# Start-up path and conditioning-vector loads: separate buffers for the modulation tiles, a reordered first normalisation, and resized weight pools

A Trainium2 kernel in Tile, reviewed for correctness before it was run.

## The reference

~~~python
import math
import jax, jax.numpy as jnp
from jax import lax
import numpy as np
D_MODEL = 1024
BATCH = 1
SEQ = 256
DEPTH = 2
N_MIXERS = 4
D_FF = 2816
N_MOD = 9
EPS = 1e-6
Q_BLOCK = 128
GRID_W = 64
POOL_WINDOWS = (2, 4, 8, 16)
N_POOL = len(POOL_WINDOWS)
POOL_GROUP = D_MODEL // N_POOL
DIFF_HEADS = 8
DIFF_HEAD_DIM = D_MODEL // DIFF_HEADS // 2
DIFF_V_DIM = 2 * DIFF_HEAD_DIM
ROPE_THETA = 500000.0
ROT_DIM = DIFF_HEAD_DIM // 4
GQA_HEADS = 8
GQA_KV_HEADS = 2
GQA_HEAD_DIM = D_MODEL // GQA_HEADS
GQA_GROUP = GQA_HEADS // GQA_KV_HEADS
GQA_Q_DIM = GQA_HEADS * GQA_HEAD_DIM
GQA_KV_DIM = GQA_KV_HEADS * GQA_HEAD_DIM
AXIAL_THETA = 10000.0
AXIAL_DIM = GQA_HEAD_DIM // 2
CONV_WIDTH = 3
kernel_name = "hybrid_interleaved_adaln_encoder"
def rms_norm(x, g):
    xf = x.astype(jnp.float32)
    y = xf * lax.rsqrt(jnp.mean(xf * xf, axis=-1, keepdims=True) + EPS)
    return (y * g.astype(jnp.float32)).astype(x.dtype)
def modulate(h, shift, scale):
    return h * (1 + scale) + shift
def swiglu(h, w_gu, w_down):
    g, u = jnp.split(h @ w_gu, 2, axis=-1)
    return (jax.nn.silu(g) * u) @ w_down
def rope_tables(pos, dim, theta):
    inv = 1.0 / (theta ** (jnp.arange(0, dim, 2, dtype=jnp.float32) / dim))
    ang = pos.astype(jnp.float32)[:, None] * inv[None, :]
    return jnp.cos(ang), jnp.sin(ang)
def rope(x, cos, sin):
    half = x.shape[-1] // 2
    xf = x.astype(jnp.float32)
    x1, x2 = xf[..., :half], xf[..., half:]
    c = cos[None, :, None, :]
    s = sin[None, :, None, :]
    return jnp.concatenate([x1 * c - x2 * s, x2 * c + x1 * s], axis=-1).astype(x.dtype)
def sweep_query_blocks(fn, q):
    b, s = q.shape[:2]
    nblk = s // Q_BLOCK
    qb = jnp.moveaxis(q.reshape((b, nblk, Q_BLOCK) + q.shape[2:]), 1, 0)
    out = jnp.moveaxis(lax.map(fn, qb), 0, 1)
    return out.reshape((b, s) + out.shape[3:])
def pool_mixer(h, pool_w, pool_scale):
    b, s, d = h.shape
    cs = jnp.concatenate([jnp.zeros((b, 1, d), jnp.float32),
                          jnp.cumsum(h.astype(jnp.float32), axis=1)], axis=1)
    t = jnp.arange(s)
    diffs = []
    for g, win in enumerate(POOL_WINDOWS):
        lo = jnp.clip(t - win // 2, 0, s)
        hi = jnp.clip(t + win // 2, 0, s)
        csg = cs[..., g * POOL_GROUP:(g + 1) * POOL_GROUP]
        mean = (jnp.take(csg, hi, axis=1) - jnp.take(csg, lo, axis=1)) / (hi - lo).astype(jnp.float32)[None, :, None]
        diffs.append(mean.astype(h.dtype) - h[..., g * POOL_GROUP:(g + 1) * POOL_GROUP])
    dgrp = jnp.stack(diffs, axis=2)
    y = jnp.einsum('bsgc,gce->bsge', dgrp, pool_w).reshape(b, s, d)
    return y * pool_scale
def diff_attention(h, w_qkv, lam, subln_g, w_o, cos, sin, layer_idx):
    b, s, d = h.shape
    q, k, v = jnp.split(h @ w_qkv, 3, axis=-1)
    q = q.reshape(b, s, 2 * DIFF_HEADS, DIFF_HEAD_DIM)
    k = k.reshape(b, s, 2 * DIFF_HEADS, DIFF_HEAD_DIM)
    v = v.reshape(b, s, DIFF_HEADS, DIFF_V_DIM)
    q = jnp.concatenate([rope(q[..., :ROT_DIM], cos, sin), q[..., ROT_DIM:]], axis=-1)
    k = jnp.concatenate([rope(k[..., :ROT_DIM], cos, sin), k[..., ROT_DIM:]], axis=-1)
    q = (q * DIFF_HEAD_DIM ** -0.5).reshape(b, s, DIFF_HEADS, 2, DIFF_HEAD_DIM)
    k = k.reshape(b, s, DIFF_HEADS, 2, DIFF_HEAD_DIM)
    lam_init = 0.8 - 0.6 * math.exp(-0.3 * layer_idx)
    lf = lam.astype(jnp.float32)
    lam_full = jnp.exp(jnp.sum(lf[0] * lf[1])) - jnp.exp(jnp.sum(lf[2] * lf[3])) + lam_init
    def block(qb):
        sc = jnp.einsum('bqhcd,bkhcd->bhcqk', qb, k, preferred_element_type=jnp.float32)
        p = jax.nn.softmax(sc, axis=-1)
        a = p[:, :, 0] - lam_full * p[:, :, 1]
        return jnp.einsum('bhqk,bkhe->bqhe', a.astype(v.dtype), v)
    o = sweep_query_blocks(block, q)
    o = rms_norm(o, subln_g) * (1 - lam_init)
    return o.reshape(b, s, d) @ w_o
def gqa_axial_attention(h, w_qkv, q_norm_g, k_norm_g, w_o, cos_r, sin_r, cos_c, sin_c):
    b, s, d = h.shape
    qkv = h @ w_qkv
    q = qkv[..., :GQA_Q_DIM].reshape(b, s, GQA_HEADS, GQA_HEAD_DIM)
    k = qkv[..., GQA_Q_DIM:GQA_Q_DIM + GQA_KV_DIM].reshape(b, s, GQA_KV_HEADS, GQA_HEAD_DIM)
    v = qkv[..., GQA_Q_DIM + GQA_KV_DIM:].reshape(b, s, GQA_KV_HEADS, GQA_HEAD_DIM)
    q = rms_norm(q, q_norm_g)
    k = rms_norm(k, k_norm_g)
    def axial(t):
        return jnp.concatenate([rope(t[..., :AXIAL_DIM], cos_r, sin_r),
                                rope(t[..., AXIAL_DIM:], cos_c, sin_c)], axis=-1)
    q = (axial(q) * GQA_HEAD_DIM ** -0.5).reshape(b, s, GQA_KV_HEADS, GQA_GROUP, GQA_HEAD_DIM)
    k = axial(k)
    def block(qb):
        sc = jnp.einsum('bqgrd,bkgd->bgrqk', qb, k, preferred_element_type=jnp.float32)
        p = jax.nn.softmax(sc, axis=-1)
        return jnp.einsum('bgrqk,bkgd->bqgrd', p.astype(v.dtype), v)
    o = sweep_query_blocks(block, q)
    return o.reshape(b, s, d) @ w_o
def short_conv_mixer(h, w_in, w_conv, w_out):
    d = h.shape[-1]
    gb, gc, u = jnp.split(h @ w_in, 3, axis=-1)
    z = gc * u
    zc = lax.conv_general_dilated(z, w_conv[:, None, :], window_strides=(1,),
                                  padding=[((CONV_WIDTH - 1) // 2, (CONV_WIDTH - 1) // 2)],
                                  dimension_numbers=('NWC', 'WIO', 'NWC'),
                                  feature_group_count=d)
    return (gb * zc) @ w_out
def setup_inputs(seed: int = 0) -> dict:
    key = jax.random.key(seed)
    ks = jax.random.split(key, 24)
    def nrm(k, shape, scale):
        return jax.random.normal(k, shape, jnp.float32) * scale
    D = D_MODEL
    return {
        "x": nrm(ks[0], (BATCH, SEQ, D), 1.0),
        "c": nrm(ks[1], (BATCH, D), 1.0),
        "mod_w": nrm(ks[2], (DEPTH, D, N_MOD * D), 0.5 * D ** -0.5),
        "mod_b": nrm(ks[3], (DEPTH, N_MOD * D), 0.02),
        "norm_g": 1.0 + nrm(ks[4], (DEPTH, 3, D), 0.1),
        "ffn_w_gu": nrm(ks[5], (DEPTH, 2, D, 2 * D_FF), D ** -0.5),
        "ffn_w_down": nrm(ks[6], (DEPTH, 2, D_FF, D), D_FF ** -0.5),
        "pool_w": nrm(ks[7], (N_POOL, POOL_GROUP, POOL_GROUP), POOL_GROUP ** -0.5),
        "pool_scale": 1.0 + nrm(ks[8], (D,), 0.1),
        "diff_w_qkv": nrm(ks[9], (D, 3 * D), D ** -0.5),
        "diff_lambda": nrm(ks[10], (4, DIFF_HEAD_DIM), 0.1),
        "diff_subln_g": 1.0 + nrm(ks[11], (DIFF_V_DIM,), 0.1),
        "diff_w_o": nrm(ks[12], (D, D), D ** -0.5),
        "gqa_w_qkv": nrm(ks[13], (D, GQA_Q_DIM + 2 * GQA_KV_DIM), D ** -0.5),
        "gqa_q_norm_g": 1.0 + nrm(ks[14], (GQA_HEAD_DIM,), 0.1),
        "gqa_k_norm_g": 1.0 + nrm(ks[15], (GQA_HEAD_DIM,), 0.1),
        "gqa_w_o": nrm(ks[16], (D, D), D ** -0.5),
        "conv_w_in": nrm(ks[17], (D, 3 * D), D ** -0.5),
        "conv_w": nrm(ks[18], (CONV_WIDTH, D), CONV_WIDTH ** -0.5),
        "conv_w_out": nrm(ks[19], (D, D), D ** -0.5),
        "final_g": 1.0 + nrm(ks[20], (D,), 0.1),
    }
def reference(x, c, mod_w, mod_b, norm_g, ffn_w_gu, ffn_w_down, pool_w, pool_scale,
              diff_w_qkv, diff_lambda, diff_subln_g, diff_w_o,
              gqa_w_qkv, gqa_q_norm_g, gqa_k_norm_g, gqa_w_o,
              conv_w_in, conv_w, conv_w_out, final_g):
    s = x.shape[1]
    t = jnp.arange(s)
    cos1, sin1 = rope_tables(t, ROT_DIM, ROPE_THETA)
    rows = s // GRID_W
    row_pos = jnp.broadcast_to(jnp.arange(rows)[:, None], (rows, GRID_W)).reshape(-1)
    col_pos = jnp.broadcast_to(jnp.arange(GRID_W)[None, :], (rows, GRID_W)).reshape(-1)
    cos_r, sin_r = rope_tables(row_pos, AXIAL_DIM, AXIAL_THETA)
    cos_c, sin_c = rope_tables(col_pos, AXIAL_DIM, AXIAL_THETA)
    c_act = jax.nn.silu(c)
    for i in range(DEPTH):
        mod = (c_act @ mod_w[i] + mod_b[i])[:, None, :]
        sh0, sc0, g0, sh1, sc1, g1, sh2, sc2, g2 = jnp.split(mod, N_MOD, axis=-1)
        h = modulate(rms_norm(x, norm_g[i, 0]), sh0, sc0)
        x = x + 0.5 * g0 * swiglu(h, ffn_w_gu[i, 0], ffn_w_down[i, 0])
        h = modulate(rms_norm(x, norm_g[i, 1]), sh1, sc1)
        kind = i % N_MIXERS
        if kind == 0:
            y = pool_mixer(h, pool_w, pool_scale)
        elif kind == 1:
            y = diff_attention(h, diff_w_qkv, diff_lambda, diff_subln_g, diff_w_o, cos1, sin1, i)
        elif kind == 2:
            y = gqa_axial_attention(h, gqa_w_qkv, gqa_q_norm_g, gqa_k_norm_g, gqa_w_o,
                                    cos_r, sin_r, cos_c, sin_c)
        else:
            y = short_conv_mixer(h, conv_w_in, conv_w, conv_w_out)
        x = x + g1 * y
        h = modulate(rms_norm(x, norm_g[i, 2]), sh2, sc2)
        x = x + 0.5 * g2 * swiglu(h, ffn_w_gu[i, 1], ffn_w_down[i, 1])
    return rms_norm(x, final_g)
_drawn_inputs = setup_inputs
def setup_inputs(seed=0):
    import zlib
    import numpy as np
    out = dict(_drawn_inputs(seed))
    spreads = {}
    factors = {'diff_lambda': 2.956, 'diff_subln_g': 2.836}
    for name, (base, spread) in spreads.items():
        noise = np.random.default_rng([zlib.crc32(name.encode()), seed]).standard_normal(out[name].shape)
        drawn = base * np.exp(spread * noise) if base else spread * noise
        out[name] = __import__('jax').numpy.asarray(drawn.astype(out[name].dtype))
    for name, factor in factors.items():
        out[name] = (out[name] * factor).astype(out[name].dtype)
    return out
~~~

## The kernel before

This version passed the check below.

~~~python
import math
from contextlib import ExitStack
import numpy as np
import concourse.bass as bass
import concourse.tile as tile
from concourse import mybir
from concourse.masks import make_identity
from concourse._compat import with_exitstack
F32 = mybir.dt.float32
F32R = mybir.dt.float32r
I32 = mybir.dt.int32
AF = mybir.ActivationFunctionType
ALU = mybir.AluOpType
AX = mybir.AxisListType
P = 128
D = 1024
KD = D // P
T = 256
NT = T // P
DFF = 2816
KF = DFF // P
EPS = 1e-6
HEADS = 8
WINDOWS = (2, 4, 8, 16)
LAM_INIT = 0.8 - 0.6 * math.exp(-0.3)
UW = 256
RAW_BUFS = 6
SPLIT_BUFS = 7
LOOKAHEAD = 5
U_BUFS = 3
EARLY = 3
def shape_constants():
    t = np.arange(T)
    pool = np.zeros((len(WINDOWS), T, T), np.float64)
    for g, win in enumerate(WINDOWS):
        lo = np.clip(t - win // 2, 0, T)
        hi = np.clip(t + win // 2, 0, T)
        for i in range(T):
            pool[g, lo[i]:hi[i], i] = 1.0 / (hi[i] - lo[i])
            pool[g, i, i] -= 1.0
    pool = pool.astype(np.float32).reshape(len(WINDOWS) * T, T)
    rot = 16
    inv = (np.float32(1.0) / np.float32(500000.0) ** (np.arange(0, rot, 2, dtype=np.float32) / np.float32(rot))).astype(np.float32)
    ang = (t.astype(np.float32)[None, :] * inv[:, None]).astype(np.float32)
    cos, sin = np.cos(ang), np.sin(ang)
    rope = np.stack([np.tile(cos, (16, 1)), np.tile(np.concatenate([-sin, sin]), (8, 1))], axis=1)
    return {"k_pool": pool, "k_rope": np.ascontiguousarray(rope)}
SCHED = "q0 k0 q1 S0 T0 k1 v0 q2 S1 V0 k2 v1 T1 q3 N0 V1 S2 k3 N1 v2 T2 A0 V2 S3 N2 T3 v3 A1 V3 N3 B0 B1 A2 A3 B2 B3"
DOWN_K = [(0, 4), (4, 8), (8, 12), (12, 16), (16, 19), (19, 22)]
def weight_units():
    def block(name, lead, r0, r1, c0, c1):
        return name, (*lead, slice(r0, r1), slice(c0, c1))
    def halves(name, lead, c0):
        yield block(name, lead, 0, 512, c0, c0 + UW)
        yield block(name, lead, 512, 1024, c0, c0 + UW)
    def ffn(i, s):
        first = 0
        if (i, s) == (0, 0):
            first = EARLY
            for k in range(KD):
                for n in range(2):
                    yield block("ffn_w_gu", (i, s), k * P, (k + 1) * P, n * DFF, n * DFF + EARLY * UW)
        for j in range(first, KF // 2):
            for n in range(2):
                yield from halves("ffn_w_gu", (i, s), n * DFF + j * UW)
        for dp in range(D // UW):
            for k0, k1 in DOWN_K:
                yield block("ffn_w_down", (i, s), k0 * P, k1 * P, dp * UW, (dp + 1) * UW)
    yield from ffn(0, 0)
    yield from halves("pool_w", (), 0)
    yield from halves("k_pool", (), 0)
    yield from ffn(0, 1)
    yield from ffn(1, 0)
    for tok in SCHED.split():
        n, u = tok[0], int(tok[1])
        if n in "qkv":
            yield from halves("diff_w_qkv", (), "qkv".index(n) * D + u * UW)
        elif n in "AB":
            half = n == "B"
            yield block("diff_w_o", (), half * 512, (half + 1) * 512, u * UW, (u + 1) * UW)
    yield from ffn(1, 1)
def unit_shape(ix):
    return (ix[-2].stop - ix[-2].start) // P, ix[-1].stop - ix[-1].start
VECTORS = [("modb0", 72), ("ng0", 24), ("pscale", 8), ("modb1", 72), ("ng1", 24), ("fg", 8), ("subln", 1)]
def lay_out(inputs):
    w = {n: np.asarray(inputs[n]) for n in _INS}
    consts = shape_constants()
    head = np.concatenate([np.arange(16, 64), np.arange(0, 16), np.arange(64, P)])
    order = np.concatenate([h * P + head for h in range(2 * HEADS)] + [np.arange(2 * D, 3 * D)])
    w["diff_w_qkv"] = w["diff_w_qkv"][:, order]
    w["pool_w"] = w["pool_w"].reshape(D, UW)
    w["k_pool"] = consts["k_pool"]
    units = []
    for name, ix in weight_units():
        nk, n = unit_shape(ix)
        units.append(w[name][ix].reshape(nk, P, n).transpose(1, 0, 2).reshape(-1))
    small = [w["mod_b"][0], w["norm_g"][0], w["pool_scale"], w["mod_b"][1], w["norm_g"][1], w["final_g"], w["diff_subln_g"]]
    small = np.concatenate([v.reshape(-1, P) for v in small]).T
    return {
        "x": np.ascontiguousarray(w["x"][0].reshape(T, KD, P).transpose(2, 1, 0)),
        "c": np.ascontiguousarray(w["c"]),
        "mod_w": np.ascontiguousarray(w["mod_w"].transpose(0, 2, 1)),
        "small": np.ascontiguousarray(small),
        "weights": np.concatenate(units),
        "diff_lambda": np.ascontiguousarray(w["diff_lambda"]),
        "k_rope": consts["k_rope"],
    }
@with_exitstack
def trunk(ctx: ExitStack, tc: tile.TileContext, x, c, mod_w, small, weights, diff_lambda, k_rope, out):
    nc = tc.nc
    V, S, PE = nc.vector, nc.scalar, nc.tensor
    cpool = ctx.enter_context(tc.tile_pool(name="cpool", bufs=1))
    rawp = ctx.enter_context(tc.tile_pool(name="rawp", bufs=RAW_BUFS))
    hip = ctx.enter_context(tc.tile_pool(name="hip", bufs=SPLIT_BUFS))
    lop = ctx.enter_context(tc.tile_pool(name="lop", bufs=SPLIT_BUFS))
    tmp = ctx.enter_context(tc.tile_pool(name="tmp", bufs=2))
    ps = ctx.enter_context(tc.tile_pool(name="ps", bufs=4, space=bass.MemoryType.PSUM))
    uid = [0]
    def nm(s):
        uid[0] += 1
        return f"{s}_{uid[0]}"
    def const(shape, name, dt=F32):
        return cpool.tile(shape, dt, tag=name, name=name)
    def psum():
        return ps.tile([P, 512], F32, tag="mm", name=nm("mm"), bufs=4)
    def psum2():
        return ps.tile([P, 512], F32, tag="hd", name=nm("hd"), bufs=2)
    def psmall():
        return ps.tile([P, 512], F32, tag="st", name=nm("st"), bufs=2)
    def t1k(n=T, tag="t", bufs=8):
        return tmp.tile([P, n], F32, tag=tag, name=nm(tag), bufs=bufs)
    def tiny(n, dt=F32, tag="tiny", bufs=8):
        return tmp.tile([P, n], dt, tag=tag, name=nm(tag), bufs=bufs)
    def tinyw(n, dt=F32):
        return tiny(n, dt, "tinyw", 8)
    def tinyv(n, dt=F32):
        return tiny(n, dt, "tinyv", 6)
    F = "p a t -> p (a t)"
    def col(v):
        return v.rearrange("p (k o) -> p k o", o=1)
    ident = const([P, P], "ident")
    make_identity(nc, ident)
    ones = const([P, P], "ones")
    V.memset(ones, 1.0)
    pt = psum()
    for _ in range(10):
        PE.matmul(pt[:, :P], ones, ones, start=True, stop=True)
    eps1 = const([P, 1], "eps1")
    V.memset(eps1, 1.0)
    xT = const([P, KD, T], "xT")
    xh = const([P, KD, T + 2], "xh", F32R)
    xl = const([P, KD, T], "xl", F32R)
    hh = const([P, KD, T], "hh", F32R)
    hl = const([P, KD, T], "hl", F32R)
    ahl = const([P, 2, KF, T], "ahl", F32R)
    ah, al = ahl[:, 0], ahl[:, 1]
    cact = const([P, D], "cact")
    nc.scalar.dma_start(cact, c.broadcast_to([P, D]))
    nc.scalar.dma_start(xT, x)
    vec = {}
    vecT = const([P, sum(n for _, n in VECTORS)], "vecT")
    nc.sync.dma_start(vecT, small)
    o = 0
    for name, n in VECTORS:
        vec[name] = vecT[:, o:o + n]
        o += n
    S.activation(cact, cact, AF.Silu)
    mod = [const([P, 72], "mod0"), const([P, 72], "mod1")]
    vecs = {}
    def mod_done(i, p, k0=0, k1=KD):
        n, ks = p // 3, slice(k0, k1)
        cs = slice(p * 8 + k0, p * 8 + k1)
        m = mod[i][:, cs]
        V.tensor_tensor(m, m, vec[f"modb{i}"][:, cs], ALU.add)
        if p % 3 == 0:
            vecs["sh", i, n] = mod[i][:, p * 8:p * 8 + 8]
            return
        key = ("A" if p % 3 == 1 else "G", i, n)
        if key not in vecs:
            vecs[key] = const([P, KD], f"{key[0]}{i}{p}")
        v = vecs[key][:, ks]
        if p % 3 == 1:
            V.scalar_tensor_tensor(v, m, 1.0, vec[f"ng{i}"][:, n * 8 + k0:n * 8 + k1], ALU.add, ALU.mult)
        elif n != 1:
            V.tensor_scalar(v, m, 0.5, None, ALU.mult)
        elif i == 0:
            V.tensor_tensor(v, m, vec["pscale"][:, ks], ALU.mult)
        else:
            V.tensor_copy(v, m)
    def gemv_tile(i, p, k):
        raw = rawp.tile([P, D], F32, tag="raw", name=nm("raw"))
        r0 = (p * KD + k) * P
        nc.sync.dma_start(raw, mod_w[i, r0:r0 + P, :])
        V.scalar_tensor_tensor(raw, raw, 1.0, cact, ALU.mult, ALU.mult, accum_out=mod[i][:, p * KD + k:p * KD + k + 1])
    def gemv_steps(i, p):
        for k in range(KD):
            gemv_tile(i, p, k)
            if k == KD - 1:
                mod_done(i, p)
            yield
    class Background:
        def __init__(self, parts, ticks, skip=0):
            self.steps = [g for part in parts for g in [gemv_steps(*part)] for _ in range(KD)]
            self.n, self.done, self.t, self.ticks, self.skip = len(self.steps), 0, 0, ticks - skip, skip
        def tick(self):
            if self.skip:
                self.skip -= 1
                return
            self.t += 1
            while self.done * self.ticks < self.n * self.t:
                next(self.steps[self.done])
                self.done += 1
    place = [0]
    def split_unit(nk, n):
        raw = rawp.tile([P, 1024], F32, tag="raw", name=nm("raw"))
        hi = hip.tile([P, 1024], F32R, tag="hi", name=nm("hi"))
        lo = lop.tile([P, 1024], F32R, tag="lo", name=nm("lo"))
        w = nk * n
        nc.sync.dma_start(raw[:, :w], weights[place[0]:place[0] + P * w].rearrange("(p f) -> p f", p=P))
        place[0] += P * w
        with tc.high_priority(offset=-400):
            S.activation(hi[:, :w], raw[:, :w], AF.Copy)
            V.tensor_tensor(lo[:, :w], raw[:, :w], hi[:, :w].bitcast(F32), ALU.subtract)
        return hi[:, :w].rearrange("p (k f) -> p k f", k=nk), lo[:, :w].rearrange("p (k f) -> p k f", k=nk)
    srcs = (unit_shape(ix) for _, ix in weight_units())
    ahead = []
    def prefetch(n):
        while len(ahead) < n:
            nxt = next(srcs, None)
            if nxt is None:
                return
            ahead.append(split_unit(*nxt))
    def unit(n=LOOKAHEAD + 1):
        prefetch(n)
        return ahead.pop(0)
    def prod3(o, lh, ll, rh, rl, start, stop, **kw):
        PE.matmul(o, lh, rh, start=start, stop=False, **kw)
        PE.matmul(o, lh, rl, start=False, stop=False, **kw)
        PE.matmul(o, ll, rh, start=False, stop=stop, **kw)
    def split_into(hi, lo, src, scale=None):
        if scale is None:
            S.activation(hi, src, AF.Copy)
            V.tensor_tensor(lo, src, hi.bitcast(F32), ALU.subtract)
        else:
            S.activation(hi, src, AF.Copy, scale=scale)
            V.scalar_tensor_tensor(lo, src, scale, hi.bitcast(F32), ALU.mult, ALU.subtract)
    acc = const([P, T], "acc")
    sq7 = t1k(T, "pk", 1)
    def newton(y, y0, v, t):
        V.tensor_tensor(t, y0, y0, ALU.mult)
        V.scalar_tensor_tensor(t, t, -0.5, v, ALU.mult, ALU.mult)
        V.scalar_tensor_tensor(y, t, 1.5, y0, ALU.add, ALU.mult)
    def rsqrt_small(y, v, tiny=tiny):
        n = v.shape[-1]
        yi = tiny(n, I32)
        V.tensor_scalar(yi, v.bitcast(I32), 1, None, ALU.logical_shift_right)
        V.tensor_scalar(yi, yi, -1.0, float(0x5F3759DF), ALU.mult, ALU.add)
        t = tiny(n)
        y0 = yi.bitcast(F32)
        newton(y, y0, v, t)
        newton(y, y, v, t)
        newton(y, y, v, t)
    def warm(f, after):
        S.activation(tiny(1, tag="warm", bufs=1), after, f, scale=0.0, bias=eps1)
    def norm_of(pt, y):
        v = t1k()
        V.tensor_scalar(v, pt[:, :T], 1.0 / D, EPS, ALU.mult, ALU.add)
        y0 = t1k()
        S.activation(y0, v, AF.Abs_reciprocal_sqrt)
        newton(y, y0, v, t1k())
        return y
    def rstd_rows():
        pt = psmall()
        PE.matmul(pt[:, :T], ones, acc, start=True, stop=True)
        return norm_of(pt, tmp.tile([P, T], F32, tag="rstd", name=nm("rstd"), bufs=1))
    def rstd_cols():
        pt = psmall()
        for q in range(NT):
            PE.matmul(pt[:, q:q + 1], acc[:, q * P:(q + 1) * P], ones[:, 0:1], start=True, stop=True)
        v = tiny(NT)
        V.tensor_scalar(v, pt[:, :NT], 1.0 / D, EPS, ALU.mult, ALU.add)
        y = tmp.tile([P, NT], F32, tag="rstdc", name=nm("rstdc"), bufs=2)
        y0 = tiny(NT)
        S.activation(y0, v, AF.Abs_reciprocal_sqrt)
        newton(y, y0, v, tiny(NT))
        return y
    def residual(js, psrcs, g, a=None):
        with tc.high_priority(offset=-100):
            for j, psrc in zip(js, psrcs):
                V.scalar_tensor_tensor(xT[:, j, :], psrc, g[:, j:j + 1], xT[:, j, :], ALU.mult, ALU.add)
                if a is not None:
                    split_into(xh[:, j, :T], xl[:, j, :], xT[:, j, :], a[:, j:j + 1])
    def squares(js):
        for j in js:
            if j == 0:
                S.activation(acc, xT[:, j, :], AF.Square)
            else:
                sq = t1k()
                S.activation(sq, xT[:, j, :], AF.Square)
                V.tensor_tensor(acc, acc, sq, ALU.add)
    def shift_cols(b):
        S.activation(xh[:, :, T:T + 1], col(b), AF.Copy)
        V.tensor_tensor(xh[:, :, T + 1:T + 2], col(b), xh[:, :, T:T + 1].bitcast(F32), ALU.subtract)
    def normalise(js, rstd, a, b):
        with tc.high_priority(offset=100):
            for j in js:
                t = t1k()
                first = V.scalar_tensor_tensor(t, xT[:, j, :], a[:, j:j + 1], rstd, ALU.mult, ALU.mult)
                second = S.activation(hh[:, j, :], t, AF.Identity, bias=b[:, j:j + 1])
                V.scalar_tensor_tensor(hl[:, j, :], t, b[:, j:j + 1], hh[:, j, :].bitcast(F32), ALU.add, ALU.subtract)
        return first.ins, second.ins
    def mm_deferred(os_):
        for half in range(2):
            hi, lo = unit()
            for m, o in enumerate(os_):
                cs = slice(m * P, (m + 1) * P)
                for kk in range(4):
                    k = half * 4 + kk
                    PE.matmul(o[:, :T + 2], hi[:, kk, cs], xh[:, k, :], start=(k == 0), stop=False)
                    PE.matmul(o[:, :T], hi[:, kk, cs], xl[:, k, :], start=False, stop=False)
                    PE.matmul(o[:, :T + 2], lo[:, kk, cs], xh[:, k, :], start=False, stop=(k == KD - 1))
    def pair3(pt, m, lh, ll, rh, rl, first, last):
        prod3(pt[:, m * T:(m + 1) * T], lh, ll, rh, rl, first and m == 0, last and m == 1, skip_group_check=True)
    def mm_half(pt, half, rh, rl, *ahead_):
        hi, lo = unit(*ahead_)
        for m in range(2):
            cs = slice(m * P, (m + 1) * P)
            for kk in range(4):
                k = half * 4 + kk
                pair3(pt, m, hi[:, kk, cs], lo[:, kk, cs], rh[:, k, :], rl[:, k, :], k == 0, k == KD - 1)
    def mm_rows(pt, rh, rl):
        for half in range(2):
            mm_half(pt, half, rh, rl)
    def shift_of(o):
        t = tiny(1)
        V.tensor_reduce(t, o[:, T:T + 2], AX.X, ALU.add)
        return t
    nlam = const([P, 1], "nlam")
    subs = const([P, 1], "subs")
    def attention_consts():
        rope = tmp.tile([P, 2 * T], F32, tag="rope", name="rope", bufs=1).rearrange("p (a t) -> p a t", a=2)
        vecs["rope"] = rope
        nc.sync.dma_start(rope, k_rope)
        lt = t1k()
        nc.sync.dma_start(lt, diff_lambda.rearrange("a b -> (a b)").rearrange("(o n) -> o n", o=1).broadcast_to([P, 256]))
        pr = t1k(P).rearrange("p (a c) -> p a c", a=2)
        lv = lt.rearrange("p (a b c) -> p a b c", a=2, b=2)
        V.tensor_tensor(pr, lv[:, :, 0, :], lv[:, :, 1, :], ALU.mult)
        s2 = tiny(2)
        V.tensor_reduce(s2, pr, AX.X, ALU.add)
        e2 = tiny(2)
        S.activation(e2, s2, AF.Exp)
        V.scalar_tensor_tensor(nlam, e2[:, 1:2], -LAM_INIT, e2[:, 0:1], ALU.add, ALU.subtract)
        V.tensor_scalar(subs, vec["subln"], 1.0 - LAM_INIT, None, ALU.mult)
    def ffn(i, s, ndef, nxt, parts_up, parts_down, early=()):
        n3 = 0 if s == 0 else 2
        if ndef:
            b = vecs["sh", i, n3]
            shift_cols(b)
            rstd = rstd_rows()
        back = Background(parts_up, KF // 2, ndef + len(early) // 2)
        for j in range(KF // 2):
            if (i, s, j) == (1, 0, 6):
                attention_consts()
            if j >= ndef:
                w = t1k(1024, "qk", 2)
                if j < len(early) // 2:
                    pg = early[2 * j]
                else:
                    pg = psum()
                    mm_rows(pg, hh, hl)
                S.activation(w[:, :512], pg, AF.Silu)
                if j < len(early) // 2:
                    pu = early[2 * j + 1]
                else:
                    pu = psum2() if j % 2 else psum()
                    mm_rows(pu, hh, hl)
                V.tensor_tensor(w[:, 512:], pu, w[:, :512], ALU.mult)
                fs = slice(2 * j, 2 * j + 2)
                split_into(ah[:, fs, :].rearrange(F), al[:, fs, :].rearrange(F), w[:, 512:])
                back.tick()
                continue
            pg = [psum(), psum()]
            alloc = psum2 if j % 2 else psum
            pu = [alloc(), alloc()]
            sg = [t1k(), t1k()]
            mm_deferred(pg)
            for m in range(2):
                cg = shift_of(pg[m])
                tg = t1k()
                V.tensor_tensor(tg, pg[m][:, :T], rstd, ALU.mult)
                S.activation(sg[m], tg, AF.Silu, bias=cg)
            mm_deferred(pu)
            for m in range(2):
                f = 2 * j + m
                a = t1k()
                cu = shift_of(pu[m])
                tu = t1k()
                V.tensor_tensor(tu, pu[m][:, :T], rstd, ALU.mult)
                V.scalar_tensor_tensor(a, tu, cu, sg[m], ALU.add, ALU.mult)
                split_into(ah[:, f, :], al[:, f, :], a)
            n = KD // ndef
            normalise(range(j * n, j * n + n), rstd, vecs["A", i, n3], b)
            back.tick()
        back = Background(parts_down, 24)
        warm(AF.Abs_reciprocal_sqrt, al[:, KF - 1, 0:1].bitcast(F32))
        g = vecs["G", i, n3]
        a = vecs[nxt] if nxt else None
        for dp in range(D // UW):
            po = psum()
            last = dp == D // UW - 1 and (i, s) == (1, 1)
            units = [(k0, k1, unit()) for k0, k1 in DOWN_K] if last else [(k0, k1, None) for k0, k1 in DOWN_K]
            js = (2 * dp, 2 * dp + 1)
            for ms in ((0,), (1,)) if last else ((0, 1),):
                for k0, k1, w in units:
                    hi, lo = w or unit()
                    for m in ms:
                        cs = slice(m * P, (m + 1) * P)
                        for k in range(k0, k1):
                            pair3(po, m, hi[:, k - k0, cs], lo[:, k - k0, cs], ah[:, k, :], al[:, k, :], k == 0, k == KF - 1)
                    if ms[0] == 0:
                        back.tick()
                if nxt or not last or ms[0] == 0:
                    residual([js[m] for m in ms], [po[:, m * T:(m + 1) * T] for m in ms], g, a)
                    squares([js[m] for m in ms])
                else:
                    residual([js[1]], [po[:, T:]], g)
                    S.activation(sq7, xT[:, js[1], :], AF.Square)
    def pool_mixer(nxt):
        b = vecs["sh", 0, 1]
        pw = [unit(), unit()]
        pm = [unit(), unit()]
        bb = col(b).broadcast_to([P, KD, P])
        S.activation(hh[:, :, 0:P], bb, AF.Copy)
        V.tensor_tensor(hl[:, :, 0:P], bb, hh[:, :, 0:P].bitcast(F32), ALU.subtract)
        rstd = rstd_cols()
        def group(pt, g, q, lh, ll):
            for k in range(2):
                kk = 2 * g + k
                wh, wl = pw[kk // 4]
                prod3(pt, lh[:, kk, q * P:(q + 1) * P], ll[:, kk, q * P:(q + 1) * P], wh[:, kk % 4, :], wl[:, kk % 4, :],
                      k == 0, k == 1)
        pz = [psum() for _ in range(4)]
        cb = []
        def zs(g):
            for q in range(NT):
                group(pz[g][:, q * UW:(q + 1) * UW], g, q, xh, xl)
        zs(0)
        for g in range(4):
            if g % 2 == 0:
                pt = psum2()
            group(pt[:, (g % 2) * UW:(g % 2 + 1) * UW], g, 0, hh, hl)
            if g % 2:
                cbt = t1k(512, *(("u", U_BUFS) if g < 2 else ("rope", 1)))
                S.activation(cbt, pt, AF.Copy)
                cb += [cbt[:, 0:UW], cbt[:, UW:]]
        for g in range(1, 4):
            zs(g)
        for g in range(4):
          if g % 2 == 0:
              zz = t1k(1024, "u", U_BUFS)
          z = zz[:, g % 2 * 512:(g % 2 + 1) * 512]
          for q in range(NT):
              qs = slice(q * UW, (q + 1) * UW)
              V.scalar_tensor_tensor(z[:, qs], pz[g][:, qs], rstd[:, q:q + 1], cb[g], ALU.mult, ALU.add)
          split_into(ah[:, 2 * g:2 * g + 2, :].rearrange(F), al[:, 2 * g:2 * g + 2, :].rearrange(F), z)
        for g in range(4):
            pt = psum() if g % 2 else psum2()
            for m in range(2):
                for q in range(NT):
                    prod3(pt[:, m * T:(m + 1) * T], ah[:, 2 * g + q, m * P:(m + 1) * P], al[:, 2 * g + q, m * P:(m + 1) * P],
                          pm[g // 2][0][:, 2 * (g % 2) + q, :], pm[g // 2][1][:, 2 * (g % 2) + q, :], q == 0, q == NT - 1)
                residual([2 * g + m], [pt[:, m * T:(m + 1) * T]], vecs["G", 0, 1], vecs[nxt])
        squares(range(KD))
    SWAP = list(range(8, 16)) + list(range(0, 8)) + list(range(24, 32)) + list(range(16, 24))
    ROT = slice(48, 80)
    def rotate(wk):
        pk = tmp.tile([P, T], F32, tag="pk", name=nm("pk"), bufs=1)
        for b_ in range(4):
            nc.sync.dma_start(pk[b_ * 32:b_ * 32 + 32, :], wk[ROT, b_ * T:(b_ + 1) * T])
        sw = t1k()
        V.stream_shuffle(sw, pk, SWAP)
        V.tensor_tensor(pk, pk, vecs["rope"][:, 0, :], ALU.mult)
        V.tensor_tensor(sw, sw, vecs["rope"][:, 1, :], ALU.mult)
        V.tensor_tensor(pk, pk, sw, ALU.add)
        for b_ in range(4):
            nc.sync.dma_start(wk[ROT, b_ * T:(b_ + 1) * T], pk[b_ * 32:b_ * 32 + 32, :])
    def head_weights(h, wk, st):
        qk = wk.rearrange("p (a t) -> p a t", a=2)
        s0 = 2 * (h % 4) if h >= 2 else 12 + 2 * h
        qh, ql = (xh[:, s0:s0 + 2, :T], xl[:, s0:s0 + 2, :]) if h >= 2 else (ah[:, s0:s0 + 2, :], al[:, s0:s0 + 2, :])
        with tc.high_priority(offset=100):
            split_into(qh, ql, qk)
        sc = [psum2(), psum2()]
        mx = tinyw(4)
        prs = [slice(c2 * 64, c2 * 64 + 64) for c2 in range(2)]
        for q in range(NT):
            qs = slice(q * P, (q + 1) * P)
            for n, (l, r) in enumerate(((qh, qh), (qh, ql), (ql, qh))):
                for c2, pr in enumerate(prs):
                    PE.matmul(sc[c2][:, q * T:(q + 1) * T], l[pr, 0, qs], r[pr, 1, :], start=(n == 0), stop=(n == 2))
        with tc.high_priority(offset=100):
            for c2 in range(2):
                V.tensor_reduce(mx[:, 2 * c2:2 * c2 + 2], sc[c2].rearrange("p (q t) -> p q t", q=2), AX.X, ALU.max, negate=True)
        with tc.high_priority(offset=100):
            den = tinyw(4)
            pe = t1k(1024, "u", U_BUFS)
            pe = [pe[:, :512], pe[:, 512:]]
            for c2 in range(2):
                for q in range(NT):
                    j = 2 * c2 + q
                    S.activation(pe[c2][:, q * T:(q + 1) * T], sc[c2][:, q * T:(q + 1) * T], AF.Exp,
                                 bias=mx[:, j:j + 1], accum_out=den[:, j:j + 1])
            r = tinyw(2)
            V.reciprocal(r, den[:, 2:4])
            kap = tinyw(2)
            V.scalar_tensor_tensor(kap, r, nlam, den[:, 0:2], ALU.mult, ALU.mult)
            a = pe[1]
            for q in range(NT):
                sl = slice(q * T, (q + 1) * T)
                V.scalar_tensor_tensor(a[:, sl], a[:, sl], kap[:, q:q + 1], pe[0][:, sl], ALU.mult, ALU.add)
            V.scalar_tensor_tensor(st["eps"][:, 2 * (h % 2):2 * (h % 2) + 2], den[:, 0:2], EPS, den[:, 0:2], ALU.mult, ALU.mult)
        return a
    def head_turn(h, a):
        pt = psmall()
        for q in range(NT):
            for k in range(NT):
                PE.transpose(pt[:, k * T + q * P:k * T + (q + 1) * P], a[:, q * T + k * P:q * T + (k + 1) * P], ident)
        s0 = 16 + 2 * (h % 3)
        ath, atl = (b_[:, s0:s0 + 2, :].rearrange(F) for b_ in (ah, al))
        split_into(ath, atl, pt)
        return ath, atl
    def pair_values(u, st):
        ss = tinyv(4)
        st["o"] = []
        for m in range(2):
            po = psmall()
            ath, atl = st["at", m]
            for q in range(NT):
                for k in range(NT):
                    s_ = slice(k * T + q * P, k * T + (q + 1) * P)
                    vhl = ahl[:, :, u * 2 + k, m * P:(m + 1) * P]
                    for n, at in enumerate((ath, atl)):
                        PE.matmul(po[:, q * T:(q + 1) * T].rearrange("p (n d) -> p n d", n=2), at[:, s_], vhl,
                                  start=(k + n == 0), stop=(k + n == NT))
            with tc.high_priority(offset=300):
                o = t1k(T, "o", 2)
                pv = po.rearrange("p (q n d) -> p q n d", q=2, n=2)
                ov = o.rearrange("p (q d) -> p q d", q=2)
                S.activation(ov, pv[:, :, 0, :], AF.Copy)
                V.tensor_tensor(ov, ov, pv[:, :, 1, :], ALU.add)
                st["o"].append(o)
                for q in range(NT):
                    S.activation(tmp.tile([P, P], F32, tag="o2", name=nm("o2"), bufs=1), o[:, q * P:(q + 1) * P], AF.Square,
                                 accum_out=ss[:, 2 * m + q:2 * m + q + 1])
        with tc.high_priority(offset=300):
            v = tinyv(4)
            V.scalar_tensor_tensor(v, ss, 1.0 / P, st["eps"], ALU.mult, ALU.add)
            st["y"] = y = tinyv(4)
            rsqrt_small(y, v, tinyv)
            for m in range(2):
                for q in range(NT):
                    o = st["o"][m][:, q * P:(q + 1) * P]
                    S.activation(o, o, AF.Copy, scale=y[:, 2 * m + q:2 * m + q + 1])
    def pair_turn(u, st):
        pt = psmall()
        for m in range(2):
            for q in range(NT):
                PE.transpose(pt[:, m * T + q * P:m * T + (q + 1) * P], st["o"][m][:, q * P:(q + 1) * P], ident)
        j = 8 + 2 * u
        with tc.high_priority(offset=100):
            split_into(ah[:, j:j + 2, :].rearrange(F), al[:, j:j + 2, :].rearrange(F), pt, subs)
    def attention(nxt):
        b = vecs["sh", 1, 1]
        shift_cols(b)
        rstd = rstd_rows()
        work = {}
        def qk_unit(n, u):
            if n == 0:
                work[u] = t1k(1024, "qk", 2)
            dst = work[u].rearrange("p (m n t) -> p n m t", m=2, n=2)[:, n]
            scale = 0.125 if n == 0 else 1.0
            if u < 2:
                os_ = [psum(), psum()]
                mm_deferred(os_)
                for m, o in enumerate(os_):
                    cc = shift_of(o)
                    t = t1k()
                    V.tensor_tensor(t, o[:, :T], rstd, ALU.mult)
                    if n == 0:
                        c8 = tiny(1)
                        V.tensor_scalar(c8, cc, scale, None, ALU.mult)
                        cc = c8
                    S.activation(dst[:, m], t, AF.Identity, bias=cc, scale=scale)
            else:
                pt = psum()
                mm_rows(pt, hh, hl)
                S.activation(dst, pt.rearrange("p (m t) -> p m t", m=2), AF.Copy, scale=scale)
            if n == 1:
                with tc.high_priority(offset=300):
                    rotate(work[u])
        def v_unit(u):
            pt = psum()
            for half in range(2):
                hi, lo = unit()
                for q in range(NT):
                    qs = slice(q * P, (q + 1) * P)
                    for kk in range(4):
                        k = half * 4 + kk
                        pair3(pt, q, hh[:, k, qs], hl[:, k, qs], hi[:, kk, :], lo[:, kk, :], k == 0, k == KD - 1)
            split_into(ah[:, 2 * u:2 * u + 2, :].rearrange(F), al[:, 2 * u:2 * u + 2, :].rearrange(F), pt)
        pairs = [{} for _ in range(HEADS // 2)]
        os_ = []
        for tok in SCHED.split():
            n, u = tok[0], int(tok[1])
            st = pairs[u]
            if n == "S":
                st["eps"] = tinyv(4)
                for m in range(2):
                    st["a", m] = head_weights(2 * u + m, work[u][:, m * 512:(m + 1) * 512], st)
            elif n == "T":
                for m in range(2):
                    st["at", m] = head_turn(2 * u + m, st["a", m])
            elif n == "V":
                pair_values(u, st)
            elif n == "N":
                pair_turn(u, st)
            elif n == "v":
                v_unit(u)
            elif n in "AB":
                if n == "A":
                    os_.append(psum())
                hi, lo = unit()
                for m in range(2):
                    for kk in range(4):
                        k = 4 * (n == "B") + kk
                        cs = slice(m * P, (m + 1) * P)
                        pair3(os_[u], m, hi[:, kk, cs], lo[:, kk, cs], ah[:, 8 + k, :], al[:, 8 + k, :], k == 0, k == KD - 1)
                if n == "B":
                    js = (2 * u, 2 * u + 1)
                    residual(js, [os_[u][:, m * T:(m + 1) * T] for m in range(2)], vecs["G", 1, 1], vecs[nxt])
                    squares(js)
            else:
                qk_unit("qk".index(n), u)
                if u < 2:
                    j = 4 * u + 2 * (n == "k")
                    normalise((j, j + 1), rstd, vecs["A", 1, 1], b)
    with tc.high_priority(offset=1000):
        pt = psmall()
        for half in range(2):
            sq = t1k(1024, "qk", 2)
            S.activation(sq, xT[:, 4 * half:4 * half + 4, :].rearrange(F), AF.Square)
            for k in range(4):
                PE.matmul(pt[:, :T], ones, sq[:, k * T:(k + 1) * T], start=(half + k == 0), stop=(half + k == 4))
        rstd = norm_of(pt, t1k(T, "pk", 1))
    early = [psum2(), psum2()] + [psum() for _ in range(2 * EARLY - 2)]
    def scale_and_shift(k):
        for p in (1, 0):
            gemv_tile(0, p, k)
            mod_done(0, p, k, k + 1)
        return normalise([k], rstd, vecs["A", 0, 0], mod[0][:, 0:8])
    on_v, on_s = scale_and_shift(0)
    for k in range(KD):
        with tc.issue_after(on_v), tc.issue_after(on_s):
            prefetch(2)
            if k < KD - 1:
                on_v, on_s = scale_and_shift(k + 1)
        for h in range(2):
            hi, lo = ahead.pop(0)
            for j in range(EARLY):
                for m in range(2):
                    cs = slice(j * UW + m * P, j * UW + (m + 1) * P)
                    pair3(early[2 * j + h], m, hi[:, 0, cs], lo[:, 0, cs], hh[:, k, :], hl[:, k, :], k == 0, k == KD - 1)
    ffn(0, 0, 0, ("A", 0, 1), [(0, 2), (0, 4), (0, 3), (0, 5)], [(0, 7), (0, 6)], early)
    pool_mixer(("A", 0, 2))
    ffn(0, 1, 2, ("A", 1, 0), [(0, 8), (1, 1)], [(1, 0), (1, 4)])
    ffn(1, 0, 2, ("A", 1, 1), [(1, 2), (1, 3), (1, 5)], [(1, 7), (1, 6)])
    attention(("A", 1, 2))
    ffn(1, 1, 2, None, [(1, 8)], [])
    fg = vec["fg"]
    x7 = t1k()
    V.tensor_scalar(x7, xT[:, KD - 1, :], fg[:, KD - 1:KD], None, ALU.mult)
    pt = psmall()
    for q in range(NT):
        qs = slice(q * P, (q + 1) * P)
        PE.matmul(pt[:, q:q + 1], acc[:, qs], ones[:, 0:1], start=True, stop=False)
        PE.matmul(pt[:, q:q + 1], sq7[:, qs], ones[:, 0:1], start=False, stop=True)
    v, rc = tiny(NT), tiny(NT)
    V.tensor_scalar(v, pt[:, :NT], 1.0 / D, EPS, ALU.mult, ALU.add)
    y0 = tiny(NT)
    S.activation(y0, v, AF.Abs_reciprocal_sqrt)
    newton(rc, y0, v, tiny(NT))
    for half in range(2):
        for q in range(NT):
            pt = psum()
            for k in range(4):
                j = half * 4 + k
                if q == 0 and j < KD - 1:
                    S.activation(xT[:, j, :], xT[:, j, :], AF.Copy, scale=fg[:, j:j + 1])
                xj = xT[:, j, :] if j < KD - 1 else x7
                PE.transpose(pt[:, k * P:(k + 1) * P], xj[:, q * P:(q + 1) * P], ident)
            if q == 0:
                ott = t1k(1024, "u", U_BUFS)
            ot = ott[:, q * 512:(q + 1) * 512]
            if q == 0:
                V.tensor_scalar(ot, pt, rc[:, q:q + 1], None, ALU.mult)
            else:
                S.activation(ot, pt, AF.Copy, scale=rc[:, q:q + 1])
            nc.sync.dma_start(out[0, q * P:(q + 1) * P, half * 512:(half + 1) * 512], ot)
_INS = ["x", "c", "mod_w", "mod_b", "norm_g", "ffn_w_gu", "ffn_w_down", "pool_w", "pool_scale", "diff_w_qkv",
        "diff_lambda", "diff_subln_g", "diff_w_o", "final_g"]
_OUTS = [((1, T, D), "float32")]
def kernel(**inputs):
    import concourse.bacc as _bacc
    from concourse.bass_utils import run_bass_kernel_spmd as _run
    nc = _bacc.Bacc("TRN2", target_bir_lowering=False, num_devices=1)
    feeds = lay_out(inputs)
    arrays, args = {}, []
    for name, a in feeds.items():
        arrays[f"in_{name}_dram"] = a
        args.append(nc.dram_tensor(f"in_{name}_dram", a.shape, mybir.dt.from_np(a.dtype), kind="ExternalInput").ap())
    for i, (shape, dtype) in enumerate(_OUTS):
        args.append(nc.dram_tensor(f"out_{i}_dram", shape, mybir.dt.from_np(np.dtype(dtype)), kind="ExternalOutput").ap())
    with tile.TileContext(nc) as tc:
        trunk(tc, *args)
    r = _run(nc, [arrays], core_ids=[0])
    return r.results[0]["out_0_dram"]
~~~

## The change

The change shortens the start of the kernel and smooths the background modulation GEMV. Modulation rows get their own three-deep `cond` buffers and are loaded ahead in one fixed order, so they no longer take slots from the weight stream. Steps of that GEMV are now spread over two ticks per FFN column block. The first layer's normalised input is built as `x * rstd` once, then scaled and shifted per 128-channel block on ScalarE with bias and gain folded in ahead, while extra dummy matmuls and early table loads keep TensorE and ScalarE ready.

~~~diff
--- before.py
+++ after.py
@@ -23,13 +23,15 @@
 HEADS = 8
 WINDOWS = (2, 4, 8, 16)
 LAM_INIT = 0.8 - 0.6 * math.exp(-0.3)
 UW = 256
-RAW_BUFS = 6
-SPLIT_BUFS = 7
-LOOKAHEAD = 5
+RAW_BUFS = 5
+SPLIT_BUFS = 6
+LOOKAHEAD = 4
+COND_BUFS = 3
 U_BUFS = 3
 EARLY = 3
+WARM = 12
 def shape_constants():
     t = np.arange(T)
     pool = np.zeros((len(WINDOWS), T, T), np.float64)
     for g, win in enumerate(WINDOWS):
@@ -80,8 +82,11 @@
             yield block("diff_w_o", (), half * 512, (half + 1) * 512, u * UW, (u + 1) * UW)
     yield from ffn(1, 1)
 def unit_shape(ix):
     return (ix[-2].stop - ix[-2].start) // P, ix[-1].stop - ix[-1].start
+UP = [[(0, 2), (0, 4), (0, 3), (0, 5)], [(0, 8), (1, 1)], [(1, 2), (1, 3), (1, 5)], [(1, 8)]]
+DOWN = [[(0, 7), (0, 6)], [(1, 0), (1, 4)], [(1, 7), (1, 6)], []]
+PARTS = [part for up, down in zip(UP, DOWN) for part in up + down]
 VECTORS = [("modb0", 72), ("ng0", 24), ("pscale", 8), ("modb1", 72), ("ng1", 24), ("fg", 8), ("subln", 1)]
 def lay_out(inputs):
     w = {n: np.asarray(inputs[n]) for n in _INS}
     consts = shape_constants()
@@ -142,9 +147,9 @@
     make_identity(nc, ident)
     ones = const([P, P], "ones")
     V.memset(ones, 1.0)
     pt = psum()
-    for _ in range(10):
+    for _ in range(WARM):
         PE.matmul(pt[:, :P], ones, ones, start=True, stop=True)
     eps1 = const([P, 1], "eps1")
     V.memset(eps1, 1.0)
     xT = const([P, KD, T], "xT")
@@ -153,49 +158,66 @@
     hh = const([P, KD, T], "hh", F32R)
     hl = const([P, KD, T], "hl", F32R)
     ahl = const([P, 2, KF, T], "ahl", F32R)
     ah, al = ahl[:, 0], ahl[:, 1]
+    def warm(f, after):
+        S.activation(tiny(1, tag="warm", bufs=1), after, f, scale=0.0, bias=eps1)
     cact = const([P, D], "cact")
-    nc.scalar.dma_start(cact, c.broadcast_to([P, D]))
-    nc.scalar.dma_start(xT, x)
+    for half in range(2):
+        hs = slice(half * KD // 2, (half + 1) * KD // 2)
+        nc.sync.dma_start(xT[:, hs, :], x[:, hs, :])
+    nc.sync.dma_start(cact, c.broadcast_to([P, D]))
     vec = {}
     vecT = const([P, sum(n for _, n in VECTORS)], "vecT")
-    nc.sync.dma_start(vecT, small)
+    nc.scalar.dma_start(vecT, small)
     o = 0
     for name, n in VECTORS:
         vec[name] = vecT[:, o:o + n]
         o += n
-    S.activation(cact, cact, AF.Silu)
+    warm(AF.Silu, eps1)
+    with tc.high_priority(offset=1000):
+        S.activation(cact, cact, AF.Silu)
+    warm(AF.Abs_reciprocal_sqrt, cact[:, 0:1])
     mod = [const([P, 72], "mod0"), const([P, 72], "mod1")]
     vecs = {}
-    def mod_done(i, p, k0=0, k1=KD):
-        n, ks = p // 3, slice(k0, k1)
-        cs = slice(p * 8 + k0, p * 8 + k1)
+    def mod_done(i, p):
+        n = p // 3
+        cs = slice(p * 8, p * 8 + 8)
         m = mod[i][:, cs]
         V.tensor_tensor(m, m, vec[f"modb{i}"][:, cs], ALU.add)
         if p % 3 == 0:
             vecs["sh", i, n] = mod[i][:, p * 8:p * 8 + 8]
             return
         key = ("A" if p % 3 == 1 else "G", i, n)
-        if key not in vecs:
-            vecs[key] = const([P, KD], f"{key[0]}{i}{p}")
-        v = vecs[key][:, ks]
+        v = vecs[key] = const([P, KD], f"{key[0]}{i}{p}")
         if p % 3 == 1:
-            V.scalar_tensor_tensor(v, m, 1.0, vec[f"ng{i}"][:, n * 8 + k0:n * 8 + k1], ALU.add, ALU.mult)
+            V.scalar_tensor_tensor(v, m, 1.0, vec[f"ng{i}"][:, n * 8:n * 8 + 8], ALU.add, ALU.mult)
         elif n != 1:
             V.tensor_scalar(v, m, 0.5, None, ALU.mult)
         elif i == 0:
-            V.tensor_tensor(v, m, vec["pscale"][:, ks], ALU.mult)
+            V.tensor_tensor(v, m, vec["pscale"], ALU.mult)
         else:
             V.tensor_copy(v, m)
-    def gemv_tile(i, p, k):
-        raw = rawp.tile([P, D], F32, tag="raw", name=nm("raw"))
-        r0 = (p * KD + k) * P
-        nc.sync.dma_start(raw, mod_w[i, r0:r0 + P, :])
-        V.scalar_tensor_tensor(raw, raw, 1.0, cact, ALU.mult, ALU.mult, accum_out=mod[i][:, p * KD + k:p * KD + k + 1])
+    tiles = iter([(0, p, k) for k in range(KD) for p in (1, 0)] + [(*part, k) for part in PARTS for k in range(KD)])
+    loaded = []
+    def gemv_load(n):
+        while len(loaded) < n:
+            nxt = next(tiles, None)
+            if nxt is None:
+                return
+            i, p, k = nxt
+            raw = rawp.tile([P, D], F32, tag="cond", name=nm("cond"), bufs=COND_BUFS)
+            r0 = (p * KD + k) * P
+            nc.sync.dma_start(raw, mod_w[i, r0:r0 + P, :])
+            loaded.append((nxt, raw))
+    def gemv_tile(i, p, k, out, ahead_=COND_BUFS):
+        gemv_load(ahead_)
+        which, raw = loaded.pop(0)
+        assert which == (i, p, k)
+        return V.scalar_tensor_tensor(raw, raw, 1.0, cact, ALU.mult, ALU.mult, accum_out=out)
     def gemv_steps(i, p):
         for k in range(KD):
-            gemv_tile(i, p, k)
+            gemv_tile(i, p, k, mod[i][:, p * KD + k:p * KD + k + 1])
             if k == KD - 1:
                 mod_done(i, p)
             yield
     class Background:
@@ -259,10 +281,8 @@
         y0 = yi.bitcast(F32)
         newton(y, y0, v, t)
         newton(y, y, v, t)
         newton(y, y, v, t)
-    def warm(f, after):
-        S.activation(tiny(1, tag="warm", bufs=1), after, f, scale=0.0, bias=eps1)
     def norm_of(pt, y):
         v = t1k()
         V.tensor_scalar(v, pt[:, :T], 1.0 / D, EPS, ALU.mult, ALU.add)
         y0 = t1k()
@@ -304,12 +324,11 @@
     def normalise(js, rstd, a, b):
         with tc.high_priority(offset=100):
             for j in js:
                 t = t1k()
-                first = V.scalar_tensor_tensor(t, xT[:, j, :], a[:, j:j + 1], rstd, ALU.mult, ALU.mult)
-                second = S.activation(hh[:, j, :], t, AF.Identity, bias=b[:, j:j + 1])
+                V.scalar_tensor_tensor(t, xT[:, j, :], a[:, j:j + 1], rstd, ALU.mult, ALU.mult)
+                S.activation(hh[:, j, :], t, AF.Identity, bias=b[:, j:j + 1])
                 V.scalar_tensor_tensor(hl[:, j, :], t, b[:, j:j + 1], hh[:, j, :].bitcast(F32), ALU.add, ALU.subtract)
-        return first.ins, second.ins
     def mm_deferred(os_):
         for half in range(2):
             hi, lo = unit()
             for m, o in enumerate(os_):
@@ -357,9 +376,9 @@
         if ndef:
             b = vecs["sh", i, n3]
             shift_cols(b)
             rstd = rstd_rows()
-        back = Background(parts_up, KF // 2, ndef + len(early) // 2)
+        back = Background(parts_up, KF, 2 * ndef + len(early))
         for j in range(KF // 2):
             if (i, s, j) == (1, 0, 6):
                 attention_consts()
             if j >= ndef:
@@ -368,8 +387,9 @@
                     pg = early[2 * j]
                 else:
                     pg = psum()
                     mm_rows(pg, hh, hl)
+                back.tick()
                 S.activation(w[:, :512], pg, AF.Silu)
                 if j < len(early) // 2:
                     pu = early[2 * j + 1]
                 else:
@@ -400,8 +420,9 @@
                 V.scalar_tensor_tensor(a, tu, cu, sg[m], ALU.add, ALU.mult)
                 split_into(ah[:, f, :], al[:, f, :], a)
             n = KD // ndef
             normalise(range(j * n, j * n + n), rstd, vecs["A", i, n3], b)
+            back.tick()
             back.tick()
         back = Background(parts_down, 24)
         warm(AF.Abs_reciprocal_sqrt, al[:, KF - 1, 0:1].bitcast(F32))
         g = vecs["G", i, n3]
@@ -644,40 +665,66 @@
                 qk_unit("qk".index(n), u)
                 if u < 2:
                     j = 4 * u + 2 * (n == "k")
                     normalise((j, j + 1), rstd, vecs["A", 1, 1], b)
+    xr = [t1k(1024, "qk", 2) for _ in range(2)]
     with tc.high_priority(offset=1000):
         pt = psmall()
         for half in range(2):
-            sq = t1k(1024, "qk", 2)
+            sq = t1k(1024, "u", U_BUFS)
             S.activation(sq, xT[:, 4 * half:4 * half + 4, :].rearrange(F), AF.Square)
             for k in range(4):
                 PE.matmul(pt[:, :T], ones, sq[:, k * T:(k + 1) * T], start=(half + k == 0), stop=(half + k == 4))
+        idle = psmall()
+        for _ in range(WARM):
+            PE.matmul(idle[:, :P], ones, ones, start=True, stop=True)
         rstd = norm_of(pt, t1k(T, "pk", 1))
+    def scaled_x(k0, k1):
+        n, o = k1 - k0, k0 % 4 * T
+        V.tensor_tensor(xr[k0 // 4][:, o:o + n * T].rearrange("p (k t) -> p k t", k=n), xT[:, k0:k1, :],
+                        rstd.rearrange("p (o t) -> p o t", o=1).broadcast_to([P, n, T]), ALU.mult)
+    with tc.high_priority(offset=1000):
+        scaled_x(0, 1)
     early = [psum2(), psum2()] + [psum() for _ in range(2 * EARLY - 2)]
+    b1, d = const([P, KD], "b1"), const([P, 2, KD], "d")
+    a0 = vecs["A", 0, 0] = const([P, KD], "A00")
+    sh0 = vecs["sh", 0, 0] = mod[0][:, 0:KD]
+    ng = vec["ng0"][:, 0:KD]
+    V.scalar_tensor_tensor(b1, vec["modb0"][:, KD:2 * KD], 1.0, ng, ALU.add, ALU.mult)
     def scale_and_shift(k):
+        ks = slice(k, k + 1)
         for p in (1, 0):
-            gemv_tile(0, p, k)
-            mod_done(0, p, k, k + 1)
-        return normalise([k], rstd, vecs["A", 0, 0], mod[0][:, 0:8])
-    on_v, on_s = scale_and_shift(0)
+            last = gemv_tile(0, p, k, d[:, p, ks], 1)
+        S.activation(a0[:, ks], d[:, 1, ks], AF.Identity, scale=ng[:, ks], bias=b1[:, ks])
+        S.activation(sh0[:, ks], d[:, 0, ks], AF.Identity, bias=vec["modb0"][:, ks])
+        xk = xr[k // 4][:, k % 4 * T:(k % 4 + 1) * T]
+        h = t1k()
+        with tc.high_priority(offset=100):
+            S.activation(h, xk, AF.Identity, scale=a0[:, ks], bias=sh0[:, ks])
+            second = S.activation(hh[:, k, :], xk, AF.Identity, scale=a0[:, ks], bias=sh0[:, ks])
+            third = V.tensor_tensor(hl[:, k, :], h, hh[:, k, :].bitcast(F32), ALU.subtract)
+        return last.ins, second.ins, third.ins
+    on_v, on_s, after = scale_and_shift(0)
     for k in range(KD):
         with tc.issue_after(on_v), tc.issue_after(on_s):
             prefetch(2)
+            if k < 3:
+                with tc.issue_after(after):
+                    scaled_x(1 << k, 2 << k)
             if k < KD - 1:
-                on_v, on_s = scale_and_shift(k + 1)
+                on_v, on_s, after = scale_and_shift(k + 1)
         for h in range(2):
             hi, lo = ahead.pop(0)
             for j in range(EARLY):
                 for m in range(2):
                     cs = slice(j * UW + m * P, j * UW + (m + 1) * P)
                     pair3(early[2 * j + h], m, hi[:, 0, cs], lo[:, 0, cs], hh[:, k, :], hl[:, k, :], k == 0, k == KD - 1)
-    ffn(0, 0, 0, ("A", 0, 1), [(0, 2), (0, 4), (0, 3), (0, 5)], [(0, 7), (0, 6)], early)
+    ffn(0, 0, 0, ("A", 0, 1), UP[0], DOWN[0], early)
     pool_mixer(("A", 0, 2))
-    ffn(0, 1, 2, ("A", 1, 0), [(0, 8), (1, 1)], [(1, 0), (1, 4)])
-    ffn(1, 0, 2, ("A", 1, 1), [(1, 2), (1, 3), (1, 5)], [(1, 7), (1, 6)])
+    ffn(0, 1, 2, ("A", 1, 0), UP[1], DOWN[1])
+    ffn(1, 0, 2, ("A", 1, 1), UP[2], DOWN[2])
     attention(("A", 1, 2))
-    ffn(1, 1, 2, None, [(1, 8)], [])
+    ffn(1, 1, 2, None, UP[3], DOWN[3])
     fg = vec["fg"]
     x7 = t1k()
     V.tensor_scalar(x7, xT[:, KD - 1, :], fg[:, KD - 1:KD], None, ALU.mult)
     pt = psmall()
~~~

## The check

The check is the build for the chip, then a run in the instruction-level simulator with its race detector on. The run must end, and the outputs must be finite and agree with the reference within bounds. The ways it can end:

A. it passes
B. a data race: two accesses to the same memory (SBUF, PSUM or DRAM) that nothing orders, a PSUM bank conflict among them
C. a semaphore race: a wait that different increments can meet, or an increment or clear that is not ordered with a wait and can change what the wait sees
D. deadlock or hang: instructions wait on each other for ever, whether the build finds the cycle, the simulator stops, or the run times out
E. NaN or inf turns up in an output or on the way
F. wrong values: finite, but they differ from the reference by more than the check allows
G. a read of memory that was never written or still holds another tile's data, or an access out of bounds
H. the build refuses the kernel: no space, an operand or instruction that the hardware rules do not allow, or a check of the builder such as low-precision accumulation
I. the chip stops the program with an error

## The review, before the run

**SBUF space.** Before, `raw` 6, `hi` 7 and `lo` 7 at 4 KiB came to 80 KiB. Now `raw` 5, `cond` 3, `hi` 6 and `lo` 6 also come to 80 KiB. The extra constants are `b1` (32 B) and `d` (64 B); `A00` replaces `A01`. With 32-byte padding the total was about 212,192 B per partition and becomes about 212,288 B. The Trainium skill's SBUF page gives about 208 KiB usable (212,992 B). It is tight but fits.

**Weight slots with SPLIT_BUFS = 6.**
- In the ordinary stream `unit()` prefetches to 5, so one unit in use plus four ahead fits in 6.
- `pool_mixer` holds four units with four more traced, 8 against 6. Units 7 and 8 wait, but the held units come first in tag order and their matmuls need nothing later. The old version had 9 against 7.
- The final down block, `units = [(k0, k1, unit()) for k0, k1 in DOWN_K]`, holds six units over both `ms` passes. Six slots are exactly enough, and `srcs` is exhausted there. The dp = 2 units are released by matmuls traced earlier.

**`cond` ring.** `gemv_load(3)` issues the DMA for tile n+3 only after the `scalar_tensor_tensor` on tile n has been traced, so the slot wait points backwards. During start-up `ahead_` is 1, leaving `loaded` empty. Two loaded tiles may stay resident through `pool_mixer` or `attention`, and nothing there needs those slots.

**Order assertion.** `tiles` yields 16 start-up tiles as (k, p in 1, 0), then `PARTS`, which interleaves `UP` and `DOWN` in call order. Sixteen parts cover p = 2..8 for layer 0 and p = 0..8 for layer 1.

**Tick counts.** Each of 11 `j` trips now ticks twice, 22 in total. With `skip = 2 * ndef + len(early)`, ffn(0,0) has 22 − 6 = 16 live ticks and the others 22 − 4 = 18, equal to `self.ticks`. Down blocks still tick 24 times, including the split last block. Every part therefore reaches `mod_done` before its vectors are read.

**`xr` coverage.** `scaled_x(0,1)`, then (1,2), (2,4), (4,8) at k = 0, 1, 2. Each is traced before the `scale_and_shift(k + 1)` that reads it. Both `qk` slots are free at the start; `sq` moved to `u` with three slots. The FFN's `w` tiles wait for `xr` readers traced earlier.

**`issue_after` edges.** `on_v`, `on_s` and `after` all name instructions of block k, and the dependants belong to block k+1 work. All edges point backwards in trace order. None replaces a real data dependency: `scaled_x` shares no bytes with `hl`'s subtraction, and `d` and `a0` use distinct columns.

**PSUM.** `pt` and `idle` take the two `st` banks. `idle` is only written, like the original warm-up tile. The six `early` tiles still use 2 `hd` and 4 `mm` banks.

**Numerics.** a0 = d1·ng + (modb + 1)·ng equals (1 + scale)·g, and sh0 = d0 + modb. `h` and `hh` evaluate the same affine, one stored as F32 and one as F32R, so `h - hh` is the right remainder. `accum_out` overwrites, as it did into uncleared `mod`.

**Uninitialised reads.** `warm` reads `eps1` after its memset and `cact` after its load. Only written `xr` columns are read. `vecs["A",0,0]` and `vecs["sh",0,0]` are filled per column before use.

**Shapes.** `rstd` broadcasts over a middle axis of size 1 to `[P, n, T]`. `d[:, p, ks]` is `[P, 1]`. ScalarE accepts pointer operands for both scale and bias.

The place that deserves least trust is the memory budget together with the exact six-slot fit of the final down block. Both close by count.

A 90%, B 1%, C 1%, D 3%, E 0.5%, F 1%, G 1%, H 2%, I 0.5%

Forecast: A

## The result

The version passed the check. It also gave the right result on a Trainium2 chip.

## Why

No run with a part left out is shown. That the kernel holds rests on the check passing and the chip giving the right result. Which line carries the weight is argued from the code, and every altered version below is not run.

**SBUF budget.** `raw`, `hi` and `lo` went from 6 + 7 + 7 slots to 5 + 6 + 6, and `cond` adds 3. Both sides are 20 slots of 4 KiB. The count comes to 212,288 B per partition against about 212,992 B, taking the SBUF page of the Trainium skill, which gives about 208 KiB usable. One more 4 KiB slot, for example `RAW_BUFS = 6` kept beside `COND_BUFS = 3`, would exceed that figure and the build should refuse it. The allocator's own report is not shown.

**Six slots in the last down block.** `units = [(k0, k1, unit()) for k0, k1 in DOWN_K]` keeps six split units alive, because `for ms in ((0,), (1,)) if last` reads each one twice. With `SPLIT_BUFS = 5`, the sixth unit's split, traced in the list, would wait for the first unit's slot. The holder's last reader is the first unit's m = 1 matmul, later in code. That matmul accumulates into the same `po` behind the sixth unit's m = 0 matmuls. Nothing could move, so the build would find a deadlock.

**Pool mixer.** Four units are held and four are traced ahead, 8 against 6. The splits of the last two come earlier in code than the matmuls that free slots, so they wait on later code. This is harmless: the four held units come first in tag order, and their matmuls need neither waiting unit.

**Order of the conditioning tiles.** `gemv_load` runs ahead of its consumers, so a tile must be consumed in load order. `PARTS` interleaves `UP` and `DOWN` exactly as the four `ffn` calls consume them, and `assert which == (i, p, k)` checks each tile at trace time. Listing all of `UP` before `DOWN` would trip the assert after part (0,5). The slot for each later load is freed by an already traced `scalar_tensor_tensor`.

**Ticks.** The up loop ticks twice in each of 11 trips, 22 in all. `Background(parts_up, KF, 2 * ndef + len(early))` leaves 16 live ticks for the first FFN and 18 for the others, equal to `self.ticks`. With the old arguments the first FFN would have 8 planned ticks against 19 live ones, and `self.steps[self.done]` would index past the list. With one tick per trip and the new arguments, the first FFN would have 5 live ticks and run 10 of its 32 steps. Part (0,4) would be unfinished, and `a = vecs[nxt]` would look up a key that `mod_done` had not yet stored.

**Start-up data.** `scaled_x(0, 1)` and then `scaled_x(1 << k, 2 << k)` for k = 0, 1, 2 write blocks 0 to 7 exactly once, each before the `scale_and_shift(k + 1)` that reads it. Stopping at `k < 2` would leave blocks 4 to 7, the whole second `xr` tile, unwritten, and `scale_and_shift(4)` would read a tile that nothing had written.

**Numerics.** `b1` holds (modb + 1)·g, so `scale=ng, bias=b1` applied to the dot product gives (1 + scale)·g up to rounding. `hl` is `h` minus `hh`, so the pair reproduces `h` whatever `hh` was rounded to, up to the rounding of `hl` itself, which is also stored as F32R. `accum_out` into the uncleared `d` is the same form the earlier passing version used into the uncleared `mod`.

**Not settled.** No times are shown, so whether the start-up became shorter is open. Whether the `issue_after` edges matter at all for correctness is not tested; by the code they order issue only.

## On a chip

A simulator pass leaves open whether each ACTIVATE meets its function in the active table set on silicon: the Trainium skill's ScalarE page says a missing function does not fault but writes a wrong, smooth result, and that the compiler back end normally prevents it. Here the chip run gave the right result, so nothing in values stays open for that run; start-up time does.

## The review in hindsight

The forecast was right. The deciding step was counting the reduced pools against their largest users: "Six slots are exactly enough" for the final down block, together with the memory sum before and after. The tick count, 16 and 18 live ticks equal to `self.ticks`, and the match of `PARTS` to call order closed the other way the change could have failed at trace time.

One statement was inaccurate. The review says of the `issue_after` edges that "the dependants belong to block k+1 work". `prefetch(2)` inside those blocks splits the two units that the same trip k consumes in its `early` matmuls. The conclusion survives, because `on_v` and `on_s` are block k's GEMV and its `hh` activation, and neither reads those weights; the edges still point backwards.

## What to carry to other kernels

When slots move from one pool to another, recount the tightest user of the shrunken pool, above all a loop that keeps units alive for a second pass, and redo the memory sum with real sizes. When loads are issued ahead from one fixed list, compare that list with the order of consumption, and keep an assert that checks it at trace time. When calls per trip change, recompute every planned count and skip that depends on them.
